# A change to a kernel

A Trainium2 kernel in raw Bass. Each change is traced through the code before it is run; then its result is given, and at the end why.

## The inputs

From the reference program:

~~~python
D_MODEL = 1024
BATCH = 1
SEQ = 1024
DEPTH = 1
N_MEM = 256
EPS = 1e-6
POOL_WINDOWS = (2, 4, 8, 16)
N_POOL_GROUPS = len(POOL_WINDOWS)
POOL_WIDTH = D_MODEL // 2
POOL_GC = POOL_WIDTH // N_POOL_GROUPS
FOX_HEADS = 8
FOX_DH = 64
FOX_WIDTH = FOX_HEADS * FOX_DH
Q_BLOCK = 128
GATE_WIDTH = 2 * D_MODEL
IN_SPLITS = (POOL_WIDTH, POOL_WIDTH + FOX_WIDTH, POOL_WIDTH + 2 * FOX_WIDTH,
             POOL_WIDTH + 3 * FOX_WIDTH, POOL_WIDTH + 3 * FOX_WIDTH + FOX_HEADS)
IN_COLS = POOL_WIDTH + 3 * FOX_WIDTH + FOX_HEADS + GATE_WIDTH
X_HEADS = 4
X_DH = 128
X_WIDTH = X_HEADS * X_DH
D_FF = ((8 * D_MODEL // 3 + 255) // 256) * 256
kernel_name = "hybrid_pool_fox_gated_block"
_drawn_inputs = setup_inputs
def setup_inputs(seed: int = 0) -> dict:
    key = jax.random.key(seed)
    ks = jax.random.split(key, 24)
    f32 = jnp.float32
    def nrm(k, shape, fan_in):
        return jax.random.normal(k, shape, f32) * (fan_in ** -0.5)
    def gain(k, shape):
        return 1.0 + 0.05 * jax.random.normal(k, shape, f32)
    L = DEPTH
    return {
        "x": jax.random.normal(ks[0], (BATCH, SEQ, D_MODEL), f32),
        "mem": jax.random.normal(ks[1], (BATCH, N_MEM, D_MODEL), f32),
        "norm_mix_g": gain(ks[2], (L, D_MODEL)),
        "w_in": nrm(ks[3], (L, D_MODEL, IN_COLS), D_MODEL),
        "b_forget": 3.0 + 0.5 * jax.random.normal(ks[4], (L, FOX_HEADS), f32),
        "b_gate": 0.02 * jax.random.normal(ks[5], (L, GATE_WIDTH), f32),
        "pool_w": nrm(ks[6], (L, N_POOL_GROUPS, POOL_GC, POOL_GC), POOL_GC),
        "pool_scale": gain(ks[7], (L, POOL_WIDTH)),
        "w_pool_out": nrm(ks[8], (L, POOL_WIDTH, D_MODEL), POOL_WIDTH),
        "w_fox_out": nrm(ks[9], (L, FOX_WIDTH, D_MODEL), FOX_WIDTH),
        "w_out": nrm(ks[10], (L, D_MODEL, D_MODEL), D_MODEL),
        "norm_x_g": gain(ks[11], (L, D_MODEL)),
        "norm_mem_g": gain(ks[12], (L, D_MODEL)),
        "w_xq": nrm(ks[13], (L, D_MODEL, X_WIDTH), D_MODEL),
        "w_xkv": nrm(ks[14], (L, D_MODEL, 2 * X_WIDTH), D_MODEL),
        "w_xo": nrm(ks[15], (L, X_WIDTH, D_MODEL), X_WIDTH),
        "norm_ffn_g": gain(ks[16], (L, D_MODEL)),
        "w_ffn_in": nrm(ks[17], (L, D_MODEL, 2 * D_FF), D_MODEL),
        "w_ffn_out": nrm(ks[18], (L, D_FF, D_MODEL), D_FF),
        "norm_final_g": gain(ks[19], (D_MODEL,)),
    }
def setup_inputs(seed=0):
    import zlib
    import numpy as np
    out = dict(_drawn_inputs(seed))
    spreads = {}
    factors = {'b_gate': 8.0, 'norm_x_g': 8.0, 'norm_mem_g': 7.502, 'norm_ffn_g': 8.0}
    for name, (base, spread) in spreads.items():
        noise = np.random.default_rng([zlib.crc32(name.encode()), seed]).standard_normal(out[name].shape)
        drawn = base * np.exp(spread * noise) if base else spread * noise
        out[name] = __import__('jax').numpy.asarray(drawn.astype(out[name].dtype))
    for name, factor in factors.items():
        out[name] = (out[name] * factor).astype(out[name].dtype)
    return out
~~~

## The kernel

This version passes the check below. Parts that the changes do not touch are left out, as marked.

~~~python
from contextlib import ExitStack
import concourse.bass as bass
from concourse import mybir
FP32 = mybir.dt.float32
F32R = mybir.dt.float32r
ALU = mybir.AluOpType
ACT = mybir.ActivationFunctionType
AX = mybir.AxisListType.X
P = 128
S = 1024
D = 1024
T = S // P
KD = D // P
HALF = 512
EPS = 1e-6
WINDOWS = (2, 4, 8, 16)
NG = len(WINDOWS)
PAD = 16
POOL_W = D // 2
HEADS, DH = 8, 64
PAIRS = HEADS // 2
# ... lines 22 to 50 left out
P1, P2, P3, P7, P5, P6, P4 = range(7)
# ... lines 52 to 77 left out
FREED = {P2: "C11", P3: "C12", P7: "U3", P5: "C22", P6: "U2", P4: "C21"}
NF = 16
PAIR_COL = ([COL_G + 2 * P * i for i in range(4)] + [COL_G + D, 0, 2 * P, COL_G + D + 2 * P, COL_G + D + 4 * P]
            + [COL_V, COL_V + 2 * P, COL_Q, COL_K, COL_Q + 2 * P, COL_K + 2 * P, COL_G + D + 6 * P])
GATE_OF = {0: 0, 1: 2, 2: 4, 3: 6, 4: 8, 7: 10, 8: 12, 15: 14}
U_PAIRS, V_PAIRS, QK0, QK_REST = (5, 6), (9, 10), (11, 12), (13, 14)
LAST_PAIR = NF - 1
STEADY = (P1, P2, P3, P6, P5, P7, P4)
# ... lines 86 to 92 stand in the diff
NTH1 = {gq: n for n, gq in enumerate(ORDER1)}
N_STAGE, N_FRONT = len(STAGE), len(ORDER1)
RING1 = 6
LEAD1 = 4
QUADS = ("C11", "C12", "C21", "C22")
# ... lines 98 to 116 stand in the diff
    copied, summed, stored, signed = {}, {}, {}, {}
    nc_, ns_, ng_ = 0, 0, 0
    for n, (g, q) in enumerate(STAGE):
        for what in {P1: ("p1",), P6: ("u2",), P7: ("u3",)}.get(q, ()):
            nc_ += 1
            copied[what, g] = nc_
        for what in summed_at(g, q):
            ns_ += 1
            summed[what, g] = ns_
            if g in GATE_OF and g != LAST_PAIR and what in QUADS:
# ... lines 127 to 135 left out
FX, FEV, FST, FSIG = front_counts()
def front_bank(g, q):
    if g < EARLY:
        return {P2: 4 + g % 2, P3: 4 + 2 * (g % 2), P5: 5 + 2 * (g % 2), P4: 4 + 2 * (g % 2)}.get(q, g)
    x, y, z, w = front_banks(g)
    return {P1: x, P6: x, P7: x, P2: y, P4: y, P3: z, P5: w}[q]
def front_banks(g):
# ... lines 143 to 149 stand in the diff
          w_fox_out, w_out, norm_x_g, norm_mem_g, w_xq, w_xkv, w_xo, norm_ffn_g, w_ffn_in,
          w_ffn_out, norm_final_g, out):
    x2, mem2, out2 = x[0], mem[0], out[0]
    w_in, w_out, w_xq, w_xkv, w_xo = w_in[0], w_out[0], w_xq[0], w_xkv[0], w_xo[0]
# ... lines 154 to 162 left out
    with ctx:
# ... lines 164 to 191 left out
        ident = keep("ident", [P, P])
        ident_r = keep("ident_r", [P, P], F32R)
        mask = keep("mask", [P, P])
        mask_r = keep("mask_r", [P, P], F32R)
        x_t = [place(f"x_t{i}", kb, [P, D]) for i, kb in enumerate((64, 68, 72, 76, 80, 84, 172, 156))]
# ... lines 197 to 215 left out
        d_hi = place("d_hi", 0, [P, NG, S], F32R)
        d_lo = place("d_lo", 16, [P, NG, S], F32R)
        qk_first = place("qk_first", 148, [P, 2, HALF])
        qk_st = place("qk_st", 32, [P, 2, HALF])
# ... lines 220 to 291 left out
        consts_set, small_in, gain_in = sem("consts_set"), sem("small_in"), sem("gain_in")
# ... lines 293 to 295 left out
        f_copied, f_ev, f_signed, def_ev = sem("f_copied"), sem("f_ev"), sem("f_signed"), sem("def_ev")
# ... lines 297 to 302 left out
        d_in, d_hi_ready, d_lo_ready, mix_done, mix_hi, mix_lo = ([sem(f"d_in{i}") for i in range(2)], sem("d_hi_ready"), sem("d_lo_ready"),
# ... lines 304 to 309 left out
        qk_hi, qk_lo, q2_zeroed, negc_loaded = sem("qk_hi"), sem("qk_lo"), sem("q2_zeroed"), [sem(f"negc_loaded{i}") for i in range(3)]
# ... lines 311 to 327 left out
        s_sum, op_hi, op_lo, prod_done = sem("s_sum"), sem("op_hi"), sem("op_lo"), sem("prod_done")
        p1_ready, ev, silu_ready, hid_ready, h_summed, hs_stored = (sem("p1_ready"), sem("ev"), sem("silu_ready"), sem("hid_ready"),
                                                                    sem("h_summed"), sem("hs_stored"))
        quad_in = {q: [sem(f"quad_in_{q}{i}") for i in range(len(GROUPS))] for q in ("B11", "B22")}
        quad_all = {q: sem(f"quad_in_{q}") for q in ("B12", "B21")}
# ... lines 333 to 363 left out
        def half_of(h):
            return slice(h * HALF, (h + 1) * HALF)
        def tile_of(t):
            return slice(t * P, (t + 1) * P)
        slot_hi = [w_hi[(C_XO + 1 + i // 2) % SLOTS][:, half_of(i % 2)] for i in range(6)] + [t[:, :] for t in late_hi]
        slot_lo = [w_lo[(C_XO + 1 + i // 2) % SLOTS][:, half_of(i % 2)] for i in range(6)] + [t[:, :] for t in late_lo]
        front_hi = [w_hi[i // 2][:, half_of(i % 2)] for i in range(RING1)]
        front_lo = [w_lo[i // 2][:, half_of(i % 2)] for i in range(RING1)]
        def front_raw(g, half):
            return raw_f[half] if g % 2 == 0 else w_raw[half][:, :].rearrange("p (k n) -> p k n", n=2 * P)
        def front_operand(g, q):
            if g in (2, 3) and q in (P1, P2):
                return e_raw[g - 2][0 if q == P1 else 1][:, :, :]
            if q in (P1, P2, P4):
                return front_raw(g, 0 if q == P1 else 1)[:, :, P:] if q == P4 else front_raw(g, 0 if q == P1 else 1)[:, :, 0:P]
            return by_k(s_sum1[:, {P7: 0, P6: 1, P3: 2, P5: 3}[q], :])
# ... lines 380 to 386 stand in the diff
        def quadrant(g, i):
            r, h = divmod(i, 2)
            if g in U_PAIRS:
                return u_sb[:, 2 * (g - U_PAIRS[0]) + r, PAD + h * HALF:PAD + (h + 1) * HALF]
            return c_first[:, g, :] if g < EARLY and i == 0 else c_st[:, i, :]
        def stored_row(g, i):
            r, h = divmod(i, 2)
            if g in GATE_OF:
                return gate_dram[GATE_OF[g] + r][:, half_of(h)]
            row = {11: -1, 12: 2, 13: 1, 14: 4}[g] + r
            return qk_dram[row][:, half_of(h)]
# ... lines 398 to 417 left out
        def _(sp):
# ... lines 419 to 439 left out
            def load_front(g):
                sp.wait_ge(op_lo, NTH1[g - 2, P4] + 1)
# ... lines 442 to 444 left out
            def store_c(g, what):
# ... lines 446 to 448 left out
                if g == LAST_PAIR and what != "C11":
                    sp.wait_ge(def_ev, {"C21": 2, "C22": 3, "C12": 4}[what])
                elif g in GATE_OF and g != LAST_PAIR:
                    sp.wait_ge(f_signed, FSIG[what, g])
                else:
                    sp.wait_ge(f_ev, FEV[what, g])
                sp.dma_start(stored_row(g, i), c_first[:, g, :] if g < EARLY and i == 0 else c_st[:, i, :]).then_inc(c_stored[i], 16)
# ... lines 456 to 458 left out
            for t in range(4):
                sp.dma_start(x_t[t][:], x2[tile_of(t), :]).then_inc(x_loaded[t], 16)
            for g in range(2):
                load_first(g, 0)
            for t in range(4, T):
                sp.dma_start(x_t[t][:], x2[tile_of(t), :]).then_inc(x_loaded[t], 16)
# ... lines 465 to 484 left out
            for g in range(EARLY, LAST_PAIR):
# ... lines 486 to 488 left out
                for what in ("C12", "C22", "C21"):
                    store_c(g, what)
                for i in {7: (0, 1), 8: (2,), 9: (3,)}.get(g, ()):
                    store_d(i)
            store_c(LAST_PAIR, "C11")
            def load_qk(p, r):
                which, h = divmod(r, 2)
                i = r % 2
                if (p, r) in ((2, 0), (2, 1)):
                    sp.wait_ge(prod_done, N_STAGE + 3)
                if p > 1 or r >= 2:
                    sp.wait_ge(qk_lo, 8 * p + 2 * r - 2 if r >= 2 else 8 * p - 4 + 2 * r + 2)
# ... lines 501 to 516 stand in the diff
                    store_c(LAST_PAIR, "C21")
                if u == 2:
                    sp.wait_ge(prod_done, N_STAGE + 2)
                    for e in range(2):
                        sp.wait_ge(d_stored[e], 32)
                    for g in range(NG):
# ... lines 523 to 536 stand in the diff
                if u == PAIRS * T:
                    sp.wait_ge(w_used, C_FO)
                    for i in range(4):
                        sp.wait_ge(c_stored[i], 16 * FST[i, LAST_PAIR])
                    for m in range(KD):
                        sp.dma_start(gf[m][:], gate_dram[KD + m]).then_inc(gf_in[m // 4], 16)
                if u in SPLIT_AT:
                    load_raw(SPLIT_AT[u] + 2)
            for n in range(SPLIT_AT[PAIRS * T] + 3, C_FF):
                load_raw(n)
            def load_pair(g):
                if g >= 2:
                    sp.wait_ge(op_lo, N_FRONT + NTH[g - 2, P4] + 1)
# ... lines 550 to 568 left out
            def load_quad(q, i):
                two_, col = {"B11": (0, 0), "B12": (0, 1), "B21": (1, 0), "B22": (1, 1)}[q]
                sp.wait_ge(prod_done, N_FRONT + N_PROD - {"B11": 5, "B22": 4, "B12": 1, "B21": 0}[q])
# ... lines 572 to 597 left out
        def _(pool):
            nc.gpsimd.memset(ident[:], 0.0).then_inc(consts_set, 1)
            nc.gpsimd.memset(mask[:], 0.0).then_inc(consts_set, 1)
            nc.gpsimd.memset(minus_half[:], -0.5).then_inc(consts_set, 1)
            pool.wait_ge(consts_set, 3)
            nc.gpsimd.affine_select(out=ident[:], in_=ident[:], compare_op=ALU.not_equal, fill=1.0, base=0,
                                    pattern=[[-1, P]], channel_multiplier=1).then_inc(consts_set, 1)
            nc.gpsimd.affine_select(out=mask[:], in_=mask[:], compare_op=ALU.is_ge, fill=MASKED, base=0,
                                    pattern=[[-1, P]], channel_multiplier=1).then_inc(consts_set, 1)
            nc.gpsimd.iota(count_i[:], pattern=[[1, PAD]], base=1, channel_multiplier=0).then_inc(consts_set, 1)
# ... lines 608 to 621 left out
            def front_sum(g, i):
# ... lines 623 to 625 left out
                if i == 0:
                    for half in range(2):
                        pool.wait_ge(pair_in[g % 2][half], 16 * (g // 2 + 2))
                    if g:
                        pool.wait_ge(op_lo, NTH1[g - 1, P7] + 1)
# ... lines 631 to 647 left out
            for t in range(4):
                pool.wait_ge(xn_ready, 4 + t + 1)
                nc.gpsimd.tensor_tensor(tok_f[:, t, :], x_t[4 + t][:, 0:HALF], x_t[t][:, 0:HALF], ALU.subtract).then_inc(t_sum, 1)
            nc.gpsimd.memset(f_w[:, :, HEADS:F_ROWS].bitcast(FP32), 0.0).then_inc(consts_set, 1)
            for i in range(4):
                front_sum(0, i)
            for t in range(4):
                pool.wait_ge(unit_done, 12 + t + 1)
                nc.gpsimd.tensor_tensor(tok_f[:, t, :], x_t[4 + t][:, HALF:], tok_f[:, t, :], ALU.subtract).then_inc(t_sum, 1)
            for i in range(4):
                front_sum(1, i)
            for t in range(4):
                pool.wait_ge(unit_done, 16 + t + 1)
                nc.gpsimd.tensor_tensor(tok_f[:, t, :], tok_f[:, t, :], x_t[t][:, HALF:], ALU.subtract).then_inc(t_sum, 1)
# ... lines 662 to 672 left out
            pool.wait_ge(op_lo, NTH1[LAST_PAIR - 1, P4] + 1)
# ... lines 674 to 709 left out
            def w_sums(g):
                for half in range(2):
                    pool.wait_ge(pair_in[g % 2][half], 8 * NF + 16 * (g // 2 + 2))
                if g:
                    pool.wait_ge(op_lo, N_FRONT + NTH[g - 1, P6] + 1)
# ... lines 715 to 766 left out
            for k in range(NJ):
                pool.wait_ge(t_split, 2 * NJ + k + 1)
                nc.gpsimd.tensor_tensor(wq["B12"][:, k, :], wq["B12"][:, k, :], wq["B11"][:, k, :], ALU.add).then_inc(quad_sum, 1)
            for k in range(NJ):
                pool.wait_ge(quad_sum, NJ + k + 1)
                pool.wait_ge(quad_all["B21"], 16 * len(GROUPS))
                nc.gpsimd.tensor_tensor(wq["B11"][:, k, :], wq["B12"][:, k, :], wq["B21"][:, k, :], ALU.subtract).then_inc(quad_sum, 1)
# ... lines 774 to 780 left out
        def _(act):
            def split_hi(n):
# ... lines 783 to 785 left out
                else:
                    act.wait_ge(prod_done, (N_STAGE + 2, N_FRONT, N_STAGE)[n])
                w = width(n)
                nc.scalar.activation(w_hi[n % SLOTS][:, 0:w], w_raw[n % RAWS][:, 0:w], ACT.Copy).then_inc(hi_ready, 1)
            def square(n, src, junk):
                if n:
                    act.wait_ge(ss_ready, n)
                nc.scalar.activation(junk, src, ACT.Square, accum_out=ss[:, n:n + 1]).then_inc(ss_ready, 1)
            def xt_hi_of(n, bank, dst):
                act.wait_ge(xt_done, n + 1)
                nc.scalar.activation(dst, two(bank).rearrange("p (k n) -> p k n", n=P), ACT.Copy).then_inc(xt_hi, 1)
# ... lines 797 to 800 left out
            def front_unit_hi(u):
                q, t, bank = front_unit(u)
                act.wait_ge(unit_done, u + 1)
                if u == 24:
                    act.wait_ge(op_lo, 2 * EARLY)
                nc.scalar.activation(h_hi[q][:, :, tile_of(t)], by_k(ps[:, bank, :]), ACT.Copy).then_inc(unit_hi, 1)
            def front_hi_of(n):
                g, q = ORDER1[n]
                if n >= RING1:
                    act.wait_ge(prod_done, n - RING1 + 1)
                if g < 2 and q in (P1, P2):
                    act.wait_ge(pair_in[g][0 if q == P1 else 1], 16)
                elif g < EARLY and q in (P1, P2):
                    act.wait_ge(raw_loaded[g - 2], 32)
                elif q in (P1, P2, P4):
                    act.wait_ge(pair_in[g % 2][0 if q == P1 else 1], 16 * (g // 2 + 2))
# ... lines 817 to 825 stand in the diff
                                             scale=DH ** -0.5).then_inc(qk_hi, 1)
                    nc.scalar.activation((k1 if which else q1)[p % 2][a][own, half_of(h)], src[own, :], ACT.Copy,
                                         scale=1.0 if which else DH ** -0.5).then_inc(qk_hi, 1)
            def quadrant_ready(g, q):
                if g == LAST_PAIR or not summed_at(g, q):
# ... lines 831 to 833 left out
                if g in GATE_OF:
                    m = GATE_OF[g] + i // 2
                    act.wait_ge(f_ev, FEV[what, g])
                    nc.scalar.activation(quadrant(g, i), quadrant(g, i), ACT.Sigmoid, bias=bg[:, m:m + 1]).then_inc(f_signed, 1)
                if g in QK0 and i < 2:
                    act.wait_ge(f_ev, FEV[what, g])
                    qk_hi_of(0, 2 * (g - QK0[0]) + i, c_st[:, i, :])
            for t in range(3):
                front_square(t)
# ... lines 843 to 854 stand in the diff
            for n, (g, q) in enumerate(STAGE):
                if q == P1:
                    act.wait_ge(prod_done, n + 1)
                    if g:
                        act.wait_ge(f_ev, FEV["C11", g - 1])
                    nc.scalar.activation(p1_t[:], ps[:, front_bank(g, q), :], ACT.Copy).then_inc(f_copied, 1)
                if q == P6:
                    act.wait_ge(prod_done, n + 1)
                    if g:
                        act.wait_ge(f_ev, FEV["C12", g - 1])
                    nc.scalar.activation((u2_last if g == LAST_PAIR else u2_t)[:], ps[:, front_bank(g, q), :],
                                         ACT.Copy).then_inc(f_copied, 1)
                if q == P7:
                    act.wait_ge(prod_done, n + 1)
                    if g:
                        act.wait_ge(f_ev, FEV["C21", g - 1])
                    nc.scalar.activation(u3_t[:], ps[:, front_bank(g, q), :], ACT.Copy).then_inc(f_copied, 1)
                if q == P1 and g - 1 in V_PAIRS:
# ... lines 873 to 875 left out
                    for i in range(4):
# ... lines 877 to 879 left out
                        nc.scalar.activation(v_sb[:, 4 * h:4 * h + 4, c0:c0 + P], by_k(ps[:, front_banks(g - 1)[i], :]),
                                             ACT.Copy).then_inc(v_copied, 1)
                for u in UNITS_AFTER.get(n, ()):
                    front_unit_hi(u)
                if n == 8:
                    act.wait_ge(f_w_step, 2)
                    nc.scalar.activation(f_w[:, :, 0:HEADS], f_raw[:], ACT.Copy).then_inc(f_w_step, 1)
# ... lines 887 to 889 left out
                    quadrant_ready(*STAGE[n - 1])
                if (g, q) == (1, P7):
                    act.wait_ge(f_moved, 1)
                    act.wait_ge(unit_lo, 28)
                    for h in range(2):
                        nc.scalar.activation(f_b[:, half_of(h)], ps[F_ROWS:F_ROWS + HEADS, 5 * h, :], ACT.Copy).then_inc(f_moved, 1)
                if (g, q) == (2, P5):
                    act.wait_ge(f_step, 4)
                    nc.scalar.activation(f_c[:], f_b[:], ACT.Exp).then_inc(f_moved, 1)
                if (g, q) == (2, P6):
                    act.wait_ge(f_step, 5)
# ... lines 901 to 911 stand in the diff
                    for s in range(4):
                        act.wait_ge(c_stored[s], 16 * FST[s, LAST_PAIR])
                nc.scalar.activation(o_sb[:, v // T, tile_of(v % T)], ps[:, 6, 0:P], ACT.Copy).then_inc(pv_copied, 1)
            def o_hi_of(p):
                act.wait_ge(pv_copied, T * (p + 1))
                nc.scalar.activation(o_hi[p][:], o_sb[:, p, :], ACT.Copy).then_inc(o_hi_ready, 1)
            for u in range(PAIRS * T + 1):
                p, i = divmod(u, T)
                if u in SPLIT_AT:
                    split_hi(SPLIT_AT[u])
# ... lines 922 to 924 left out
                def copy_groups(part):
                    for g, (a, j0, n) in part:
                        act.wait_ge(pt_done, groups_before(u - 1) + g + 1)
                        nc.scalar.activation(prob_t[:, a, j0 * P:(j0 + n) * P], ps[:, 4 + g % 2, 0:n * P],
                                             ACT.Copy).then_inc(pt_copied, 1)
                copy_groups(groups[:2])
                if u < PAIRS * T:
                    n = (i + 1) * P
                    for a in range(2):
                        act.wait_ge(sc_biased, 2 * u + a + 1)
                        nc.scalar.activation(prob[u % 2][:, a, 0:n], prob[u % 2][:, a, 0:n], ACT.Exp,
# ... lines 936 to 945 stand in the diff
                        act.wait_ge(mix_done, m + 1)
                    else:
# ... lines 948 to 957 stand in the diff
            o_hi_of(PAIRS - 1)
            for m in (6, 7):
                act.wait_ge(gf_in[1], 64)
                nc.scalar.activation(gf[m][:], gf[m][:], ACT.Sigmoid, bias=bg[:, KD + m:KD + m + 1]).then_inc(gate_ready, 1)
            for j in range(4):
                split_hi(C_FO + 3 + j)
                for m in (2 * j, 2 * j + 1):
                    act.wait_ge(z_sum, m + 1)
                    nc.scalar.activation(z_hi[:, m, :], gf[m][:], ACT.Copy).then_inc(z_hi_ready, 1)
# ... lines 967 to 979 left out
            for s in range(10):
# ... lines 981 to 985 left out
                if s in (2, 4):
                    act.wait_ge(w_used, C_XK + s)
                    nc.scalar.activation(xk_hi[:, s - 2:s, :], ps[:, s // 2 - 1, :].rearrange("p (h m) -> p h m", m=MEM),
                                         ACT.Copy).then_inc(kv_hi, 1)
                if s == 8:
                    act.wait_ge(w_used, C_XQ)
                    for t in range(2):
                        nc.scalar.activation(xv_hi[:, t, :], ps[:, 4 + t, :], ACT.Copy).then_inc(kv_hi, 1)
                if s >= 2:
                    xt_hi_of(XT_CROSS + s - 2, cross_banks(s - 2), hx_hi[:, :, tile_of(s - 2)])
            def xpt_hi_of(h, half):
                act.wait_ge(xpt_done, 2 * h + half + 1)
                nc.scalar.activation(xpt_hi[:], ps[:, 4:6, :], ACT.Copy).then_inc(xpt_hi_ready, 1)
            def xo_hi_of(h, half):
                act.wait_ge(xpv_done, 2 * h + half + 1)
                nc.scalar.activation(xo_hi[:, h, half_of(half)], ps[:, 6 + half, :], ACT.Copy).then_inc(xo_hi_ready, 1)
            def xq_hi_of(h, half):
# ... lines 1003 to 1006 left out
                nc.scalar.activation(xq_hi[:, half_of(half)], ps[:, half, :], ACT.Copy).then_inc(xq_hi_ready, 1)
# ... lines 1008 to 1033 left out
            def operand_hi(n):
                g, q = ORDER[n]
                if n >= RING:
                    act.wait_ge(prod_done, N_FRONT + n - RING + 1)
# ... lines 1038 to 1041 left out
                if q in (P1, P2, P4):
                    act.wait_ge(pair_in[g % 2][0 if q == P1 else 1], 8 * NF + 16 * (g // 2 + 2))
                else:
                    act.wait_ge(s_sum, 4 * NF + 4 * g + {P7: 1, P6: 2, P3: 3, P5: 4}[q])
                nc.scalar.activation(by_k(slot_hi[n % RING]), operand(g, q), ACT.Copy).then_inc(op_hi, 1)
            def unit_hi_of(u):
                q, t, bank = unit_of(u)
                act.wait_ge(unit_done, 28 + u + 1)
                nc.scalar.activation(hf_hi[q][:, :, tile_of(t)], by_k(ps[:, bank, :]), ACT.Copy).then_inc(unit_hi, 1)
# ... lines 1051 to 1067 left out
            def silu_of(j, i):
                act.wait_ge(ev, EV[("C11", "C22", "C21", "C12")[i], 2 * j])
                nc.scalar.activation(gbuf[:, i, :], gbuf[:, i, :], ACT.Silu).then_inc(silu_ready, 1)
            def split2_hi(n):
# ... lines 1072 to 1074 left out
                else:
                    act.wait_ge(prod_done, N_FRONT + NTH[PAIRS_F - 1, P7] + 1)
                    act.wait_ge(op_lo, N_FRONT + N_PROD)
                act.wait_ge(s_in[n % SLOTS2], 16 * (n // SLOTS2 + 1))
                nc.scalar.activation(s2_hi[n % SLOTS2][:], s_raw(n % SLOTS2), ACT.Copy).then_inc(s_split_hi, 1)
# ... lines 1080 to 1085 left out
                nc.scalar.activation(t2_hi[n % SLOTS2][:], wq[T_AT[i]][:, k, :], ACT.Copy).then_inc(t_split_hi, 1)
            for n, (g, q) in enumerate(ORDER):
                if q == P1:
                    act.wait_ge(prod_done, N_FRONT + n + 1)
# ... lines 1090 to 1093 left out
                    nc.scalar.activation(p1_sb[g % 2][:], ps[:, n % 8, :], ACT.Copy).then_inc(p1_ready, 1)
# ... lines 1095 to 1105 left out
            for n in range(SLOTS2, STEPS):
                split2_hi(n)
                if NJ + 3 <= n < NJ + 7:
                    t = n - NJ - 3
                    act.wait_ge(step_done, NJ)
                    nc.scalar.activation(p1_f[:, t, :], ps[:, BANKS2[0][t], :], ACT.Copy).then_inc(p1f_ready, 1)
                if n == NJ + 3:
                    act.wait_ge(hs_stored, 32 * NJ)
                if NJ + 3 <= n < NJ + 7:
                    i = n - NJ - 3
                    a, half = divmod(i, 2)
                    act.dma_start(xf[:, 4 * a:4 * a + 4, half_of(half)],
                                  xr_dram[4 * a:4 * a + 4, :, half_of(half)].rearrange("t p n -> p t n")).then_inc(x_loaded[i], 16)
# ... lines 1119 to 1122 left out
        def _(dve):
# ... lines 1124 to 1138 left out
            def minus_hi(out, a, hi, done):
                nc.vector.tensor_tensor(out, a, hi.bitcast(FP32), ALU.subtract).then_inc(done, 1)
# ... lines 1141 to 1143 left out
            dve.wait_ge(consts_set, 6)
# ... lines 1145 to 1149 left out
            def front_unit_lo(u):
                q, t, bank = front_unit(u)
                dve.wait_ge(unit_hi, u + 1)
                if u == 24:
                    dve.wait_ge(c_stored[0], 16 * EARLY)
                minus_hi(h_lo[q][:, :, tile_of(t)], by_k(ps[:, bank, :]), h_hi[q][:, :, tile_of(t)], unit_lo)
            def front_lo_of(n):
                dve.wait_ge(op_hi, n + 1)
                minus_hi(by_k(front_lo[n % RING1]), front_operand(*ORDER1[n]), by_k(front_hi[n % RING1]), op_lo)
            def quadrant_free(g, i):
                if g in U_PAIRS or g < EARLY and i == 0:
# ... lines 1161 to 1163 left out
                before = [e for e in range(EARLY if i == 0 else 0, g) if (i, e) in FST]
                if before:
                    dve.wait_ge(c_stored[i], 16 * FST[i, before[-1]])
            def front_evict(n, g, q):
                y, z, w = (ps[:, front_bank(g, b), :] for b in (P2 if q == P2 else P4, P3, P5))
                if q == P2:
                    dve.wait_ge(prod_done, n + 1)
# ... lines 1171 to 1177 stand in the diff
                    quadrant_free(g, 1)
                    dve.wait_ge(f_ev, FEV["U4", g])
                    nc.vector.tensor_tensor(quadrant(g, 1), z, u2_t[:], ALU.add).then_inc(f_ev, 1)
                if q == P7:
                    dve.wait_ge(f_copied, FX["u3", g])
                    quadrant_free(g, 3)
                    nc.vector.tensor_tensor(quadrant(g, 3), w, u3_t[:], ALU.add).then_inc(f_ev, 1)
                if q == P4:
                    dve.wait_ge(prod_done, n + 1)
                    quadrant_free(g, 2)
                    nc.vector.tensor_tensor(quadrant(g, 2), u3_t[:], y, ALU.subtract).then_inc(f_ev, 1)
# ... lines 1189 to 1199 left out
            def log_sigmoid(part):
# ... lines 1201 to 1209 left out
                if 2 <= part < 6:
                    quarter = slice((part - 2) * 2 * P, (part - 1) * 2 * P)
                    fstep(nc.vector.reciprocal(f_d[:, quarter], f_b[:, quarter]))
                if part == 6:
                    fstep(nc.vector.tensor_tensor(f_d[:], f_d[:], f_c[:], ALU.mult))
                    fstep(nc.vector.tensor_tensor(f_d[:], f_d[:], f_e[:], ALU.mult))
                if part == 7:
# ... lines 1217 to 1219 left out
                if part == 8:
                    fstep(nc.vector.scalar_tensor_tensor(out=f_d[:], in0=f_a[:], scalar=0.0, in1=f_d[:],
                                                         op0=ALU.min, op1=ALU.subtract))
                    fstep(nc.vector.memset(f_b[:], 1.0))
                if part == 9:
                    nc.vector.tensor_tensor_scan(out=f_c[:], data0=f_b[:], data1=f_d[:], initial=0.0,
                                                 op0=ALU.mult, op1=ALU.subtract).then_inc(f_step, 1)
            LOG_AT = {(2, P3): 0, (2, P5): 1, (2, P7): 2, (2, P4): 3, (3, P3): 4, (3, P5): 5, (3, P6): 6, (3, P7): 7, (3, P4): 8, (4, P1): 9}
            steps = [0]
            def step(ins):
                steps[0] += 1
                ins.then_inc(win_step, 1)
                dve.wait_ge(win_step, steps[0])
            def window(g, e):
                src = win[(e - 1) % 2] if e else u_sb[:, g, :]
                if e == 0 and g % 2 == 0:
                    dve.wait_ge(f_ev, FEV["C21", U_PAIRS[g // 2]])
                step(nc.vector.tensor_tensor(win[e % 2][:, PAD:], src[:, PAD:], src[:, PAD - (1 << e):PAD + S - (1 << e)], ALU.add))
            def less_token(g):
                w = WINDOWS[g]
                u, src, d = u_sb[:, g, :], win[g % 2], pooled[g % 2]
                if g >= 2:
                    dve.wait_ge(d_stored[g % 2], 16)
                step(nc.vector.scalar_tensor_tensor(out=d[:], in0=src[:, PAD:], scalar=1.0 / w, in1=u[:, PAD:],
                                                    op0=ALU.mult, op1=ALU.subtract))
                step(nc.vector.tensor_tensor(d[:, 0:w], src[:, PAD:PAD + w], inv_count[:, 0:w], ALU.mult))
                nc.vector.tensor_tensor(d[:, 0:w], d[:, 0:w], u[:, PAD:PAD + w], ALU.subtract).then_inc(d_ready, 1)
# ... lines 1247 to 1256 stand in the diff
                    else:
                        nc.vector.scalar_tensor_tensor(out=q2[p % 2][a][own, half_of(h)], in0=src[own, :], scalar=DH ** -0.5,
                                                       in1=q1[p % 2][a][own, half_of(h)].bitcast(FP32),
                                                       op0=ALU.mult, op1=ALU.subtract).then_inc(qk_lo, 1)
            def zero_q2(i):
                for a in range(2):
                    other = slice((1 - a) * DH, (2 - a) * DH)
                    nc.vector.memset(q2[i][a][other, :].bitcast(FP32), 0.0).then_inc(q2_zeroed, 1)
            def token_less(t):
                dve.wait_ge(t_sum, t + 1)
                nc.vector.tensor_tensor(x_t[4 + t][:, 0:HALF], x_t[4 + t][:, HALF:], x_t[4 + t][:, 0:HALF],
                                        ALU.subtract).then_inc(t3_ready, 1)
            for t in range(3):
                front_norm(t)
# ... lines 1271 to 1282 stand in the diff
            for n, (g, q) in enumerate(STAGE):
                if (g, q) == (U_PAIRS[0], P1):
                    dve.wait_ge(negc_stored, 16)
# ... lines 1286 to 1289 left out
                if (g, q) == (QK0[0], P1):
                    for i in range(2):
                        dve.wait_ge(d_stored[i], 32)
                    zero_q2(0)
                front_evict(n, g, q)
                for u in UNITS_AFTER.get(n, ()):
# ... lines 1296 to 1321 left out
            def last_pair(d):
                dve.wait_ge(prod_done, N_STAGE + d + 1)
                bank = ps[:, 7, :]
                if d == 0:
                    dve.wait_ge(f_copied, FX["u2", LAST_PAIR])
# ... lines 1327 to 1334 left out
                if d == 3:
                    quadrant_free(LAST_PAIR, 1)
                    nc.vector.tensor_tensor(c_st[:, 1, :], bank, u2_last[:], ALU.add).then_inc(def_ev, 1)
            def pool_gated(v):
                c, h = divmod(v, 2)
                if v % 4 < 3:
                    dve.wait_ge(po_done, 3 * (v // 4) + v % 4 + 1)
                else:
                    dve.wait_ge(w_used, C_PO + v // 4 + 1)
                dve.wait_ge(g_in[v % 2], 16 * (v // 2 + 1))
                nc.vector.tensor_tensor(za[c][:, half_of(h)], ps[:, 7, :], g_st[:, v % 2, :], ALU.mult).then_inc(za_done, 1)
# ... lines 1346 to 1353 stand in the diff
                for a in range(2 if u < PAIRS * T else 0):
                    h = 2 * p + a
                    dve.wait_ge(sc_done, 2 * u + a + 1)
                    dve.wait_ge(negc_loaded[h % 3], 16 * (h // 3 + 1))
                    if u >= 2:
                        dve.wait_ge(pt_done, groups_before(u - 1))
# ... lines 1360 to 1366 stand in the diff
                    nc.vector.reciprocal(prob_inv[:, b, a:a + 1], prob_sum[:, b, a:a + 1]).then_inc(inv_ready, 1)
                    dve.wait_ge(inv_ready, 2 * u + a + 1)
                    nc.vector.tensor_scalar(prob[b][:, a, 0:n], prob[b][:, a, 0:n], prob_inv[:, b, a:a + 1], None,
# ... lines 1370 to 1389 stand in the diff
            for j in range(4):
                for c in range(2):
                    m = 2 * j + c
# ... lines 1393 to 1408 left out
            def add(t, n, earlier, outs, used, turns=0):
# ... lines 1410 to 1415 left out
                nc.vector.tensor_tensor(xr[:, t, half_of(n)], ps[:, t, :], xr[:, t, half_of(n)], ALU.add).then_inc(xr_added, 1)
# ... lines 1417 to 1539 left out
            def evict(g, q):
# ... lines 1541 to 1543 left out
                if q == P2:
                    dve.wait_ge(prod_done, N_FRONT + NTH[g, P2] + 1)
# ... lines 1546 to 1549 left out
                    nc.vector.tensor_tensor(c11, bank_of(g, P2), p1, ALU.add).then_inc(ev, 1)
                    if up:
                        multiplied(j, 0, EV["C11", g])
                if q == P6:
                    dve.wait_ge(prod_done, N_FRONT + NTH[g, P6] + 1)
                    nc.vector.tensor_tensor(u2_sb[:], bank_of(g, P6), p1, ALU.add).then_inc(ev, 1)
                    dve.wait_ge(ev, EV["U2", g])
                    nc.vector.tensor_tensor(u3_sb[:], bank_of(g, P7), u2_sb[:], ALU.add).then_inc(ev, 1)
                    nc.vector.tensor_tensor(u2_sb[:], bank_of(g, P5), u2_sb[:], ALU.add).then_inc(ev, 1)
                    dve.wait_ge(ev, EV["U3", g])
                    nc.vector.tensor_tensor(c22, bank_of(g, P5), u3_sb[:], ALU.add).then_inc(ev, 1)
                    dve.wait_ge(ev, EV["U4", g])
                    nc.vector.tensor_tensor(c12, bank_of(g, P3), u2_sb[:], ALU.add).then_inc(ev, 1)
# ... lines 1563 to 1565 left out
                if q == P4:
                    dve.wait_ge(prod_done, N_FRONT + NTH[g, P4] + 1)
                    nc.vector.tensor_tensor(c21, u3_sb[:], bank_of(g, P4), ALU.subtract).then_inc(ev, 1)
# ... lines 1569 to 1645 left out
        def _(pe):
# ... lines 1647 to 1670 left out
            def front_unit_of(u):
# ... lines 1672 to 1682 left out
                elif u == 25:
                    pe.wait_ge(f_ev, FEV["C22", 0])
                elif u >= 8:
                    pe.wait_ge(unit_lo, u - 1)
                src = front_source(u)
# ... lines 1688 to 1690 left out
            def front_product(n, bank, k0, k1):
# ... lines 1692 to 1697 left out
                if k1 == 4:
                    last.then_inc(prod_done, 1)
            def forget_products():
                pe.wait_ge(consts_set, 7)
# ... lines 1702 to 1709 left out
            def v_transposes(g):
                pe.wait_ge(f_ev, FEV["C21", g])
# ... lines 1712 to 2027 left out
            def unit(u):
                q, t, bank = unit_of(u)
                if u < 8:
                    pe.wait_ge(xn_ready, N_FFN + t + 1)
                    src = xn_a4[t][:, half_of(u % 2)]
                else:
                    pe.wait_ge(unit_lo, 28 + u - 3)
                    i = (u - 8) % 5
                    if i == 0:
                        pe.wait_ge(xn_ready, N_FFN + 4 + t + 1)
                        src = xn_b2[t % 2][:, HALF:]
                    else:
                        pe.wait_ge(t_sum, 12 + 4 * t + i)
                        src = tok_t[:, i - 1, :]
# ... lines 2042 to 2107 left out
def kernel(**inputs):
# ... lines 2109 to 2113 left out
    for name in _INS:
        a = np.ascontiguousarray(inputs[name])
        arrays[f"in_{name}"] = a
        args.append(nc.dram_tensor(f"in_{name}", a.shape, mybir.dt.from_np(a.dtype), kind="ExternalInput").ap())
    args.append(nc.dram_tensor("out_x", (1, S, D), FP32, kind="ExternalOutput").ap())
    build(nc, *args)
    return run_bass_kernel_spmd(nc, [arrays], core_ids=[0]).results[0]["out_x"]
~~~

## The check

Each version is built for the chip and then run in the instruction-level simulator with its race detector on. The run must end, and the outputs must be finite and agree with the reference within bounds. A version can fail by a data race, a semaphore race, a deadlock, NaN or inf, wrong values, a read of memory that it has not written, or a refusal by the build. The simulator fills memory that was never written with NaN and refuses most reads of bytes that still belong to an earlier tile. The race detector takes semaphore waits and drains, with what follows from them, as order. Queue order serves between TensorE's matmuls and transposes, except in the row-tile case below; on another engine it does not order a compute instruction's write after an earlier compute instruction's read, whatever the distance. It also counts as data races, when nothing orders them, two engines on one PSUM bank and 32-partition quadrant, reads included; two matmuls from different row tiles of one tiling mode into one bank and quadrant; and two Pool instructions in which different Q7 cores both read or both write the same 16 partitions, the cores being counted from each operand's start partition. A wait on an engine's compute instruction covers its earlier compute instructions. Most reads of SBUF or PSUM bytes last written under another tensor's name are refused, padding included.

## Change 1, to the kernel above

~~~diff
--- before.py
+++ after.py
@@ -86,7 +86,7 @@
 EARLY = 4
 STAGE = ([(g, q) for g in range(EARLY) for q in (P1, P2)]
          + [(0, P3), (0, P5), (0, P6), (0, P7), (1, P3), (1, P5), (0, P4), (1, P6), (1, P7), (1, P4)]
-         + [(g, q) for g in (2, 3) for q in (P3, P5, P6, P7, P4)]
+         + [(g, q) for g in (2, 3) for q in (P3, P6, P5, P7, P4)]
          + [(g, q) for g in range(EARLY, LAST_PAIR) for q in STEADY] + [(LAST_PAIR, q) for q in (P1, P2, P6)])
 DEFER = (P7, P4, P5, P3)
 ORDER1 = STAGE + [(LAST_PAIR, q) for q in DEFER]
@@ -98,19 +98,20 @@
 T_UNITS = ("B22", "T1", "T2", "T3", "T4")
 UNITS_AFTER = {2: (8, 9), 3: (10, 11), 4: (12, 13), 5: (14, 15), 7: (16, 17), 8: (18, 19), 9: (20, 21, 22, 23),
                12: (24, 25), 13: (26, 27)}
-UNITS_FOR = {(0, P1): 7, (0, P2): 8, (0, P3): 12, (0, P5): 16, (0, P6): 20, (0, P7): 24, (0, P4): 28}
+UNITS_FOR = {(0, P1): 4, (0, P2): 8, (0, P3): 12, (0, P5): 16, (0, P6): 20, (0, P7): 24, (0, P4): 28}
 SPLITS_IN = {0: (3,), 2: (4, 5), 3: (6,), 4: (7,), 5: (8,), 6: (9,), 7: (10, 11), 9: (12,), 10: (13, 14), 11: (15,), 12: (16,), 13: (17,)}
-SPLIT_AT = {4: 0, 9: 1, 10: 2, 12: 3, 18: 4, 23: 5, 28: 6, 32: 7}
-FIRST_FILL = (2, 2, 2, 2, 1, 0, 1, 1, 0, 1, 1, 0, 1, 0, 1, 0, 1, 0, 1, 1, 2, 1, 2, 1)
-DEFER_DONE = {0: 0, 1: 1, 4: 2, 8: 3}
-MIXED_IN = {9: (0, 1), 10: (2, 3, 4), 11: (5, 6, 7)}
+SPLIT_AT = {4: 0, 8: 1, 10: 2, 12: 3, 18: 4, 23: 5, 28: 6, 32: 7}
+FIRST_FILL = (2, 2, 2, 2, 1, 0, 1, 1, 0, 1, 1, 0, 1, 1, 0, 1, 1, 1, 1, 1, 1, 1, 1, 1, 0, 2, 2, 2, 2)
+DEFER_DONE = {0: 0, 1: 1, 4: 2, 7: 3}
+MIXED_IN = {8: (0,), 9: (1, 2), 10: (3, 4), 11: (5, 6, 7)}
 FILL = [0]
 for part in range(8 * T):
-    FILL.append(FILL[-1] + (FIRST_FILL[part] if part < 24 else (2, 2, 1, 1, 2)[(part - 24) % 5]))
+    FILL.append(FILL[-1] + (FIRST_FILL[part] if part < 29 else (2, 2, 1, 1, 2)[(part - 24) % 5]))
 GATED_IN = {part: v for part in range(24, 8 * T) for v in range(16) if FILL[part] <= 24 + 4 * v + 3 < FILL[part + 1]}
+SPLIT_HI = {1: (0, 0, 1), 2: (0, 1, 2), 3: (1, 0, 1), 4: (1, 1, 2), 5: (2, 0, 2), 6: (3, 0, 2)}
 MIX_BANK = (3, 7, 1)
 def summed_at(g, q):
-    return {P2: ("C11",), P6 if g < EARLY else P5: ("U4", "C12"), P7: ("C22",), P4: ("C21",)}.get(q, ())
+    return {P2: ("C11",), P6 if g < 2 else P5: ("U4", "C12"), P7: ("C22",), P4: ("C21",)}.get(q, ())
 def splits_in(n):
     return SPLITS_IN.get(n, (n + LEAD1,) if 14 <= n < N_FRONT - LEAD1 else ())
 def front_counts():
@@ -143,7 +144,7 @@
     return (2, 3, 6, 7) if g % 2 else (0, 1, 4, 5)
 def front_unit(u):
     if u < 8:
-        return ("B11", "B21")[u % 2], u // 2, u
+        return ("B11", "B21")[u // 4], u % 4, u
     i, t = divmod(u - 8, 4)
     return T_UNITS[i], t, 6 + u % 2 if u < 24 else (0, 5)[u % 2]
 def build(nc, x, mem, norm_mix_g, w_in, b_forget, b_gate, pool_w, pool_scale, w_pool_out,
@@ -380,7 +381,7 @@
         def front_source(u):
             q, t, bank = front_unit(u)
             if u < 8:
-                return x_t[t][:, half_of(u % 2)]
+                return x_t[t][:, half_of(u // 4)]
             if q == "B22":
                 return x_t[4 + t][:, HALF:]
             return x_t[4 + t][:, 0:HALF] if q == "T3" else tok_f[:, t, :]
@@ -501,16 +502,17 @@
                 else:
                     for s in range(4):
                         sp.wait_ge(c_stored[s], 16 * FST[s, QK_REST[1]])
+                    sp.wait_ge(prod_done, N_STAGE)
                 sp.dma_start((qk_first if p == 1 else qk_st)[:, i, :], qk_dram[3 * which + p - 1][:, half_of(h)]).then_inc(qk_in[i], 16)
             def load_gate(v):
                 if v >= 2:
                     sp.wait_ge(za_done, v - 1)
                 c, h = divmod(v, 2)
                 sp.dma_start(g_st[:, v % 2, :], gate_dram[c][:, half_of(h)]).then_inc(g_in[v % 2], 16)
+            for r in range(2):
+                load_qk(1, r)
             load_raw(0)
             load_raw(1)
-            for r in range(2):
-                load_qk(1, r)
             for u in range(PAIRS * T + 1):
                 p, i = divmod(u, T)
                 if u == 1:
@@ -523,14 +525,14 @@
                         sp.dma_start(d_lo[:, g, :].bitcast(FP32), d_dram[g]).then_inc(d_in[g // 2], 16)
                 if u == 4:
                     store_c(LAST_PAIR, "C22")
-                if u == 8:
+                if u == 7:
                     store_c(LAST_PAIR, "C12")
                     for v in range(2):
                         load_gate(v)
-                if i in (0, 2) and p + 1 < PAIRS:
-                    load_qk(p + 1, i // 2 + 2)
-                if i in (4, 6) and p + 2 < PAIRS:
-                    load_qk(p + 2, i // 2 - 2)
+                if i in (3, 5) and p + 1 < PAIRS:
+                    load_qk(p + 1, (i + 1) // 2)
+                if i in (6, 7) and p + 2 < PAIRS:
+                    load_qk(p + 2, i - 6)
                 for part in (2 * u, 2 * u + 1):
                     if part in GATED_IN and GATED_IN[part] < 14:
                         load_gate(GATED_IN[part] + 2)
@@ -817,9 +819,9 @@
                 else:
                     act.wait_ge(s_sum, 4 * g + {P7: 1, P6: 2, P3: 3, P5: 4}[q])
                 nc.scalar.activation(by_k(front_hi[n % RING1]), front_operand(g, q), ACT.Copy).then_inc(op_hi, 1)
-            def qk_hi_of(p, r, src):
+            def qk_hi_of(p, r, src, a0=0, a1=2):
                 which, h = divmod(r, 2)
-                for a in range(2):
+                for a in range(a0, a1):
                     own, other = slice(a * DH, (a + 1) * DH), slice((1 - a) * DH, (2 - a) * DH)
                     if which == 0:
                         nc.scalar.activation(q1[p % 2][a][other, half_of(h)], src[own, :], ACT.Copy,
@@ -843,12 +845,12 @@
             front_unit_hi(0)
             front_unit_hi(1)
             front_square(3)
-            for u in range(2, 6):
+            front_unit_hi(2)
+            front_hi_of(0)
+            front_unit_hi(3)
+            front_hi_of(1)
+            for u in range(4, 8):
                 front_unit_hi(u)
-            front_hi_of(0)
-            front_hi_of(1)
-            front_unit_hi(6)
-            front_unit_hi(7)
             front_hi_of(2)
             front_square(4)
             front_square(5)
@@ -901,11 +903,12 @@
                     nc.scalar.activation(f_e[:], f_d[:], ACT.Ln).then_inc(f_moved, 1)
                 for m in splits_in(n):
                     front_hi_of(m)
+                if n == 40:
+                    act.wait_ge(consts_set, 7)
+                    nc.scalar.activation(ident_r[:], ident[:], ACT.Copy).then_inc(consts_set, 1)
+                    nc.scalar.activation(mask_r[:], mask[:], ACT.Copy).then_inc(consts_set, 1)
                 if n < 2:
                     front_square(n + 6)
-            act.wait_ge(consts_set, 7)
-            nc.scalar.activation(ident_r[:], ident[:], ACT.Copy).then_inc(consts_set, 1)
-            nc.scalar.activation(mask_r[:], mask[:], ACT.Copy).then_inc(consts_set, 1)
             def pv_copy(v):
                 act.wait_ge(pv_done, v + 1)
                 if v == 2 * T:
@@ -936,10 +939,9 @@
                                              bias=neg_max[:, u % 2, a:a + 1], scale=-1.0,
                                              accum_out=prob_sum[:, u % 2, a:a + 1]).then_inc(exp_ready, 1)
                 copy_groups(groups[2:])
-                if u in (8, 9):
-                    act.wait_ge(d_in[u - 8], 32)
-                    for g in (2 * u - 16, 2 * u - 15):
-                        nc.scalar.activation(d_hi[:, g, :], d_lo[:, g, :].bitcast(FP32), ACT.Copy).then_inc(d_hi_ready, 1)
+                if 4 <= u < 8:
+                    act.wait_ge(d_in[(u - 4) // 2], 32)
+                    nc.scalar.activation(d_hi[:, u - 4, :], d_lo[:, u - 4, :].bitcast(FP32), ACT.Copy).then_inc(d_hi_ready, 1)
                 for m in MIXED_IN.get(u, ()):
                     g, h = divmod(m, 2)
                     if m < 7:
@@ -948,10 +950,10 @@
                         act.wait_ge(w_used, C_PW + 1)
                     nc.scalar.activation(d_hi[:, g, half_of(h)], ps[:, MIX_BANK[m % 3], :], ACT.Copy,
                                          scale=ps_scale[:, g:g + 1]).then_inc(mix_hi, 1)
-                if u < 3 * T and i % 2 == 0:
-                    e = i // 2
+                if u < 3 * T and i in SPLIT_HI:
+                    e, a0, a1 = SPLIT_HI[i]
                     act.wait_ge(qk_in[e % 2], 16 * (2 * p + e // 2 + 1))
-                    qk_hi_of(p + 1, e, (qk_st if p else qk_first)[:, e % 2, :])
+                    qk_hi_of(p + 1, e, (qk_st if p else qk_first)[:, e % 2, :], a0, a1)
                 if u in (27, 28, 29):
                     o_hi_of(u - 27)
             pv_copy(PAIRS * T - 1)
@@ -1171,7 +1173,7 @@
                     dve.wait_ge(f_copied, FX["p1", g])
                     quadrant_free(g, 0)
                     nc.vector.tensor_tensor(quadrant(g, 0), y, p1_t[:], ALU.add).then_inc(f_ev, 1)
-                if q == (P6 if g < EARLY else P5):
+                if q == (P6 if g < 2 else P5):
                     dve.wait_ge(prod_done, n + 1)
                     dve.wait_ge(f_copied, FX["u2", g])
                     nc.vector.tensor_tensor(u2_t[:], w, u2_t[:], ALU.add).then_inc(f_ev, 1)
@@ -1247,10 +1249,10 @@
             POOL_AT = {(7, P2): (0, 0), (7, P6): (1, 0), (7, P5): (1, 1), (8, P1): (2, 0), (8, P2): (2, 1), (8, P3): (2, 2),
                        (8, P5): (3, 0), (8, P7): (3, 1), (8, P4): (3, 2), (9, P1): (3, 3)}
             LESS_AT = {(7, P3): 0, (7, P7): 1, (8, P6): 2, (9, P2): 3}
-            def qk_lo_of(p, r, src):
+            def qk_lo_of(p, r, src, a0=0, a1=2):
                 which, h = divmod(r, 2)
-                dve.wait_ge(qk_hi, 12 * p + (4, 8, 10, 12)[r])
-                for a in range(2):
+                dve.wait_ge(qk_hi, 12 * p + (4, 8, 10, 12)[r] - (2 if a1 == 1 else 0))
+                for a in range(a0, a1):
                     own, other = slice(a * DH, (a + 1) * DH), slice((1 - a) * DH, (2 - a) * DH)
                     if which:
                         minus_hi(k1[p % 2][a][other, half_of(h)], src[own, :], k1[p % 2][a][own, half_of(h)], qk_lo)
@@ -1271,12 +1273,11 @@
             front_unit_lo(0)
             front_unit_lo(1)
             front_norm(3)
-            for u in range(2, 6):
+            front_unit_lo(2)
+            front_lo_of(0)
+            for u in range(3, 8):
                 front_unit_lo(u)
-            front_lo_of(0)
             front_lo_of(1)
-            front_unit_lo(6)
-            front_unit_lo(7)
             front_lo_of(2)
             front_norm(4)
             front_norm(5)
@@ -1346,8 +1347,6 @@
             def o_lo_of(p):
                 dve.wait_ge(o_hi_ready, p + 1)
                 minus_hi(o_lo[p][:], o_sb[:, p, :], o_hi[p][:], o_lo_ready)
-            dve.wait_ge(f_ev, FEV["C11", LAST_PAIR])
-            zero_q2(1)
             for u in range(PAIRS * T + 1):
                 p, i = divmod(u, T)
                 b, n = u % 2, (i + 1) * P
@@ -1360,7 +1359,7 @@
                     nc.vector.tensor_tensor_reduce(out=prob[b][:, a, 0:n], in0=two(2 * a)[:, 0:n], in1=negc[h % 3][:, 0:n],
                                                    scale=-1.0, scalar=HIGHEST, op0=ALU.add, op1=ALU.min,
                                                    accum_out=neg_max[:, b, a:a + 1]).then_inc(sc_biased, 1)
-                if 2 * u in GATED_IN:
+                if 2 * u in GATED_IN and i >= 4:
                     pool_gated(GATED_IN[2 * u])
                 for a in range(2 if u < PAIRS * T else 0):
                     dve.wait_ge(exp_ready, 2 * u + a + 1)
@@ -1370,20 +1369,26 @@
                                             ALU.mult).then_inc(prob_ready, 1)
                 if u in DEFER_DONE:
                     last_pair(DEFER_DONE[u])
-                if u in (8, 9):
-                    for g in (2 * u - 16, 2 * u - 15):
-                        dve.wait_ge(d_hi_ready, g + 1)
-                        minus_hi(d_lo[:, g, :], d_lo[:, g, :].bitcast(FP32), d_hi[:, g, :], d_lo_ready)
+                if u == 1:
+                    dve.wait_ge(f_ev, FEV["C11", LAST_PAIR])
+                    zero_q2(1)
+                if 5 <= u < 9:
+                    g = u - 5
+                    dve.wait_ge(d_hi_ready, g + 1)
+                    minus_hi(d_lo[:, g, :], d_lo[:, g, :].bitcast(FP32), d_hi[:, g, :], d_lo_ready)
                 for m in MIXED_IN.get(u, ()):
                     g, h = divmod(m, 2)
                     dve.wait_ge(mix_hi, m + 1)
                     nc.vector.scalar_tensor_tensor(out=d_lo[:, g, half_of(h)], in0=ps[:, MIX_BANK[m % 3], :],
                                                    scalar=ps_scale[:, g:g + 1], in1=d_hi[:, g, half_of(h)].bitcast(FP32),
                                                    op0=ALU.mult, op1=ALU.subtract).then_inc(mix_lo, 1)
+                if 2 * u in GATED_IN and i < 4:
+                    pool_gated(GATED_IN[2 * u])
                 if 2 * u + 1 in GATED_IN:
                     pool_gated(GATED_IN[2 * u + 1])
-                if u < 3 * T and i % 2 == 0:
-                    qk_lo_of(p + 1, i // 2, (qk_st if p else qk_first)[:, (i // 2) % 2, :])
+                if u < 3 * T and i - 1 in SPLIT_HI:
+                    e, a0, a1 = SPLIT_HI[i - 1]
+                    qk_lo_of(p + 1, e, (qk_st if p else qk_first)[:, e % 2, :], a0, a1)
                 if u in (27, 28, 29):
                     o_lo_of(u - 27)
             o_lo_of(PAIRS - 1)
~~~

### Trace

1. Inventory, in diff order.
- `STAGE`: for g = 2 and 3 the order P3, P5, P6 becomes P3, P6, P5. This changes `NTH1` and the walks of ACT and DVE.
- `UNITS_FOR` 7 to 4; new `SPLIT_AT`, `FIRST_FILL`, `DEFER_DONE`, `MIXED_IN`, `SPLIT_HI`; `summed_at` moves U4/C12 to P5 for g ≥ 2.
- `front_unit` and `front_source`: units 0 to 3 are B11, 4 to 7 are B21, banks 0 to 7.
- SP: `load_qk(1, r)` moved before `load_raw`, a `prod_done` wait added, load points moved.
- ACT and DVE: `qk_hi_of`/`qk_lo_of` take a0, a1; first units are reordered; `ident_r`/`mask_r` are made at n = 40; `d_hi`/`d_lo` splits at u = 4 to 8.
- DVE: the eviction condition is `q == (P6 if g < 2 else P5)`; `zero_q2(1)` moves to u == 1; `pool_gated` is placed by i.

2. Front units. Does P1 of g = 0 have its operand after `unit_lo` 4? Units 0..3 are ("B11", t = 0..3), so four `unit_lo` increments complete B11, and eight complete B21. P1 goes to bank 0, whose unit 0 has been read by then. P2 goes to bank 4, and its operand B21 needs 8. DVE runs `front_unit_lo(2)`, `front_lo_of(0)`, then unit 3. ACT runs unit 2, `front_hi_of(0)`, unit 3, so `op_hi` 1 precedes its need. Unit 3 reads x_t[3], and `front_square(3)` and `front_norm(3)` come earlier on their queues. PE's `xn_ready` wait for units below 8 is in left-out lines. What is printed closes the counts.

3. Evictions for g = 2. The stage numbers are 18 (2,P3), 19 (2,P6), 20 (2,P5), 21 (2,P7), 22 (2,P4). At n = 20 DVE waits `prod_done` 21 and `FX["u2", 2]`, then writes U4 from bank 5 (P5) and C12 from bank 4 (P3). P6 finished at n = 19, so its copy is available. `front_counts` calls the same `summed_at`, so FEV follows. C22 at P7 still reads bank 5. The sums hold.

4. Code keyed by (g, q) inside the same walks. ACT has `if (g, q) == (2, P5): act.wait_ge(f_step, 4)` with `f_c = Exp(f_b)`, and `if (g, q) == (2, P6): act.wait_ge(f_step, 5)` with `f_e = Ln(f_d)`. The diff leaves both keys alone. Before the change Exp came at n = 19 and Ln at n = 20. Now (2, P6) is n = 19 and (2, P5) is n = 20, so ACT meets the Ln wait first.

5. Can `f_step` reach 5 while ACT stands at n = 19? The steps come from DVE. `LOG_AT` gives part 0 at (2, P3), n = 18, and part 1 at (2, P5), n = 20. The body of parts 0 and 1 is left out, but the printed consumers fix the meaning. Exp needs four steps (it reads f_b), and Ln needs one more and reads f_d. The later parts form `f_d = 1/f_b`, multiply by `f_c` and by `f_e`, then take `min(f_a, 0) - f_d`. That is a log-sigmoid with ln(1 + c), where c is the Exp result. So the fifth step is the write of f_d from f_c, and a version that passes must have DVE wait for Exp's `f_moved` before it.

6. `f_moved` values on the way: ACT waits 1 at (1, P7), its two copies bring it to 3, Exp brings it to 4, Ln to 5. With Exp behind Ln on ACT, the value stays at 3. DVE after part 0 has 4 steps, reaches (2, P5), evicts U4 and C12 (the u2 copy precedes the Ln wait in iteration 19, so this is not blocked), and then part 1 needs `f_moved` 4. ACT needs `f_step` 5 first. ACT processes its queue strictly in order, as the Trainium skill's TensorE page states for ACT and DVE, so Exp cannot overtake. The cycle is ACT(Ln wait) → DVE part 1 → ACT(Exp).

7. Could another instruction raise `f_step` to 5? The printed steps belong to parts 2 and above, behind part 1 on DVE. Nothing printed outside `log_sigmoid` increments it. The wait stays unmet on every schedule.

8. A second consequence. For g = 3, `(3, P5): 5, (3, P6): 6` now run as part 4, part 6, part 5. Part 5 is the reciprocal of the last quarter, `slice(3 * 2 * P, 4 * 2 * P)`, and part 6 multiplies all of f_d. The last 256 columns would be multiplied before they are made and overwritten afterwards with the bare reciprocal. That would be wrong data, but the run stops at g = 2.

9. Split counts. For r = 0 each half gives two `qk_hi`, and `(4, 8, 10, 12)[r] - 2` with a1 == 1 waits 2, which is a = 0 exactly. For r = 1 it waits 6 and then 8. k pieces are whole, 10 and 12. DVE runs one unit later (`i - 1 in SPLIT_HI`), e.g. i = 3 finishes r = 0. `load_qk(p + 1, 2)` at i = 3 waits `qk_lo` 8(p + 1) + 2, the r = 0 total. This is consistent.

10. Fill and d. The new `FIRST_FILL` sums to 24 over its first 25 entries and 32 over all 29; part 26 takes 26 to 28, so gate v = 0 falls at part 26, u = 13. `d_hi` g = 0..3 at u = 4..7 waits `d_in[(u-4)//2]` 32; DVE follows at u = 5..8 with `d_hi_ready` g + 1, and the first mixed part is at u = 8. `zero_q2(1)` at u = 1 is before p = 1. The PE waits on these are left out.

11. `ident_r` and `mask_r` at n = 40: ACT waits `consts_set` 7 and both writes increment it. n = 40 is beyond the hang.

12. Weighing: the earliest and certain fault is the crossed wait between ACT at (2, P6) and DVE part 1 at (2, P5). The step 8 fault lies behind it. The one unseen link is part 1's wait on `f_moved`, which the data flow requires. The forecast is that the run stops with ACT on `f_step` 5, a deadlock.

Verdict before the run: it deadlocks (chance of passing: 3 in 100).

### Result

The version deadlocked.

~~~text
DeadlockException: Deadlock detected!
simulate(): machine quiescent with 11 timeline(s) still parked — deadlock:
  Core 0: DVE waits for ACT, ACT waits for DVE.
  Core 0: DVE is stuck at I-4333 (TensorTensor, kernel.py:1142): op_hi (Sem220) is 23 and must be >= 24. ACT I-1820 (Activation, kernel.py:821) would add 1, but comes 2 instructions after I-1817, where ACT is stuck; 242 more instructions would add to it.
  Core 0: ACT is stuck at I-1817 (Activation, kernel.py:903): f_step (Sem134) is 4 and must be >= 5. DVE I-4341 (TensorScalarPtr, kernel.py:1208) would add 1, but comes 5 instructions after I-4333, where DVE is stuck; 12 more instructions would add to it.
  Core 0: PL is stuck at I-902 (TensorTensor, kernel.py:633): op_lo (Sem221) is 23 and must be >= 27. DVE I-4333 (TensorTensor, kernel.py:1142) would add 1, but DVE is stuck at it; 242 more instructions would add to it.
  Core 0: SP is stuck at I-111 (DMACopy, kernel.py:456): f_signed (Sem125) is 10 and must be >= 11. ACT I-1830 (Activation, kernel.py:839) would add 1, but comes 10 in
~~~

## Trying a fix

Steps 4 to 6 found this: ACT stands at the Ln wait, `f_step` 4 of 5, with Exp behind it. DVE stops even before part 1, at split 23, because ACT owes `op_hi` 24 after Ln. The keys must follow `STAGE`; step 8's parts 5 and 6 too.

~~~diff
--- before.py
+++ after.py
@@ -896,8 +896,8 @@
                     for h in range(2):
                         nc.scalar.activation(f_b[:, half_of(h)], ps[F_ROWS:F_ROWS + HEADS, 5 * h, :], ACT.Copy).then_inc(f_moved, 1)
-                if (g, q) == (2, P5):
+                if (g, q) == (2, P6):
                     act.wait_ge(f_step, 4)
                     nc.scalar.activation(f_c[:], f_b[:], ACT.Exp).then_inc(f_moved, 1)
-                if (g, q) == (2, P6):
+                if (g, q) == (2, P5):
                     act.wait_ge(f_step, 5)
                     nc.scalar.activation(f_e[:], f_d[:], ACT.Ln).then_inc(f_moved, 1)
@@ -1227,5 +1227,5 @@
                     nc.vector.tensor_tensor_scan(out=f_c[:], data0=f_b[:], data1=f_d[:], initial=0.0,
                                                  op0=ALU.mult, op1=ALU.subtract).then_inc(f_step, 1)
-            LOG_AT = {(2, P3): 0, (2, P5): 1, (2, P7): 2, (2, P4): 3, (3, P3): 4, (3, P5): 5, (3, P6): 6, (3, P7): 7, (3, P4): 8, (4, P1): 9}
+            LOG_AT = {(2, P3): 0, (2, P6): 1, (2, P7): 2, (2, P4): 3, (3, P3): 4, (3, P6): 5, (3, P5): 6, (3, P7): 7, (3, P4): 8, (4, P1): 9}
             steps = [0]
             def step(ins):
~~~

Exp and part 1 return to n = 19, Ln to n = 20, and parts 4, 5, 6 run in order, so every forget step has its old stage number and `op_hi` 24 follows Exp. No count or tile size changes. The remaining risk is a fault behind the first stop: left-out PE waits, or `d_hi` written at u = 4 over bytes that deferred products may still read. That risk is moderate. Chance of passing: 72 in 100.

The patched version passed the check.

The run confirms that the three changed lines together let it end with right values; the patched version was not run on a chip. It cures the fault: Exp, part 1 and Ln are again in their old order by n, and no wait is added or dropped. It gives up no part of the change. The `(3, P6): 5, (3, P5): 6` half of `LOG_AT` had no run of its own. The forecast's risks, left-out PE waits and bytes under `d_hi`, were guesses at left-out lines, and the check raised neither.

## Why change 1 failed

The deciding rule is in-order issue, which the Trainium skill's TensorE page gives for ScalarE and VectorE (strict FIFO): a wait at the head of ACT's queue also holds the Exp and the split behind it. Before the change P5 stood at n = 19 and P6 at n = 20, so the name keys put Exp before Ln. A chip would hang too (not run).

The trace in hindsight. Step 4 decided it: Ln now precedes Exp on ACT. One link is false. Step 6 has DVE go on ("reaches (2, P5), evicts U4 and C12"), and step 12 repeats it as "DVE part 1 at (2, P5)". DVE parks at n = 19 in `front_lo_of(23)`, before those evictions. The `f_moved` 4 wait is not the edge in the message; it rests on the left-out body of part 1, as step 12 admits. The result confirms `f_step` 4 against 5 and that the next adder lies on DVE. Step 8's fault (parts run 4, 6, 5, last 256 columns) is real by the printed lines but was not run; the patched version's `(3, P6): 5, (3, P5): 6` removes it.

To carry over. When a stage list is reordered, search every engine's walk for branches and tables keyed by stage name. For each pair of dependent steps, recompute which comes first and what other waits of the same iteration stand between them.
